# A change to a kernel

A Trainium2 kernel in raw Bass. Each change is traced through the code before it is run; then its result is given, and at the end why.

## The inputs

From the reference program:

~~~python
D_MODEL = 1024
BATCH = 1
SEQ = 512
DEPTH = 1
CHUNK = 64
Q_BLOCK = 128
SB_HEADS = 8
SB_HD = 64
SB_DIM = SB_HEADS * SB_HD
ML_HEADS = 4
ML_HD = 128
ML_DIM = ML_HEADS * ML_HD
CONV_W = 4
MEM_LEN = 256
MEM_HEADS = 4
MEM_HD = 128
MEM_DIM = MEM_HEADS * MEM_HD
N_BRANCH = 3
N_KEYS = 128
N_EXPERTS = N_KEYS * N_KEYS
PEER_HEADS = 8
PEER_QDIM = 256
PEER_HALF = PEER_QDIM // 2
PEER_TOPK = 16
PEER_BLOCK = 128
EPS = 1e-6
IN_COLS = 3 * SB_DIM + 3 * ML_DIM + 2 * ML_HEADS + ML_DIM + MEM_DIM + N_BRANCH * D_MODEL
kernel_name = "hybrid_stickbreak_mlstm_memxattn_peer"
_drawn_inputs = setup_inputs
def setup_inputs(seed: int = 0) -> dict:
    key = jax.random.key(seed)
    ks = jax.random.split(key, 26)
    def nrm(k, shape, scale):
        return jax.random.normal(k, shape, jnp.float32) * scale
    L = DEPTH
    return {
        "x": nrm(ks[0], (BATCH, SEQ, D_MODEL), 1.0),
        "mem": nrm(ks[1], (BATCH, MEM_LEN, D_MODEL), 1.0),
        "g_mix": 1.0 + nrm(ks[2], (L, D_MODEL), 0.1),
        "w_in": nrm(ks[3], (L, D_MODEL, IN_COLS), D_MODEL ** -0.5),
        "b_igate": nrm(ks[4], (L, ML_HEADS), 0.1),
        "b_fgate": 3.0 + nrm(ks[5], (L, ML_HEADS), 0.5),
        "conv_w": nrm(ks[6], (L, CONV_W, 2 * ML_DIM), 0.5),
        "conv_b": nrm(ks[7], (L, 2 * ML_DIM), 0.02),
        "ml_norm_g": 1.0 + nrm(ks[8], (L, ML_HD), 0.1),
        "mem_norm_g": 1.0 + nrm(ks[9], (L, D_MODEL), 0.1),
        "w_mem_kv": nrm(ks[10], (L, D_MODEL, 2 * MEM_DIM), D_MODEL ** -0.5),
        "q_norm_g": 1.0 + nrm(ks[11], (L, MEM_HD), 0.1),
        "k_norm_g": 1.0 + nrm(ks[12], (L, MEM_HD), 0.1),
        "w_sb_o": nrm(ks[13], (L, SB_DIM, D_MODEL), SB_DIM ** -0.5),
        "w_ml_o": nrm(ks[14], (L, ML_DIM, D_MODEL), ML_DIM ** -0.5),
        "w_mem_o": nrm(ks[15], (L, MEM_DIM, D_MODEL), MEM_DIM ** -0.5),
        "b_gate": nrm(ks[16], (L, N_BRANCH * D_MODEL), 0.1),
        "w_out": nrm(ks[17], (L, D_MODEL, D_MODEL), D_MODEL ** -0.5),
        "g_ffn": 1.0 + nrm(ks[18], (L, D_MODEL), 0.1),
        "w_peer_q": nrm(ks[19], (L, D_MODEL, PEER_HEADS * PEER_QDIM), D_MODEL ** -0.5),
        "peer_k1": nrm(ks[20], (L, PEER_HEADS, N_KEYS, PEER_HALF), PEER_HALF ** -0.5),
        "peer_k2": nrm(ks[21], (L, PEER_HEADS, N_KEYS, PEER_HALF), PEER_HALF ** -0.5),
        "peer_u": nrm(ks[22], (L, N_EXPERTS, D_MODEL), D_MODEL ** -0.5),
        "peer_v": nrm(ks[23], (L, N_EXPERTS, D_MODEL), 0.5),
    }
def setup_inputs(seed=0):
    import zlib
    import numpy as np
    out = dict(_drawn_inputs(seed))
    spreads = {}
    factors = {'b_igate': 64.0, 'conv_b': 3.348, 'q_norm_g': 3.16, 'k_norm_g': 3.259}
    for name, (base, spread) in spreads.items():
        noise = np.random.default_rng([zlib.crc32(name.encode()), seed]).standard_normal(out[name].shape)
        drawn = base * np.exp(spread * noise) if base else spread * noise
        out[name] = __import__('jax').numpy.asarray(drawn.astype(out[name].dtype))
    for name, factor in factors.items():
        out[name] = (out[name] * factor).astype(out[name].dtype)
    return out
~~~

## The kernel

This version passes the check below. Parts that the changes do not touch are left out, as marked.

~~~python
from contextlib import ExitStack
import concourse.bass as bass
import numpy as np
from concourse import mybir
F32 = mybir.dt.float32
F32R = mybir.dt.float32r
BF16 = mybir.dt.bfloat16
U32 = mybir.dt.uint32
ALU = mybir.AluOpType
ACT = mybir.ActivationFunctionType
AX = mybir.AxisListType
P = 128
T = 512
TT = T // P
D = 1024
KD = D // P
# ... lines 17 to 21 left out
HD = 128
BANK = 512
# ... lines 24 to 46 left out
I_T, I_IF, I_N, I_KV, I_G, I_BR, I_OUT, I_PQ = 0, 16, 17, 33, 41, 65, 77, 85
# ... lines 48 to 52 left out
def gate_bank(m):
    return 6 if m == GATE_ASIDE else 7
DVE_LOW = (0, I_IF + 1) + tuple(I_KV + d for d in (1, 2, 4, 5, 7, 8, 10, 11)) + (I_PQ - 1,)
MIX_LOW = len(DVE_LOW) - 1
def gate_at(m):
    return I_KV + 2 + 3 * m if m < GATES_IN_KV else I_G + m
def weights_of(n):
    if n in KV_AT:
        n = I_KV + KV_AT.index(n)
# ... lines 62 to 67 stand in the diff
    if isinstance(value, int) and value <= 0:
        return
    eng.wait_ge(sem, value)
def build(nc, A, out, gates_dram, pre_dram, acts_dram):
    ctx = ExitStack()
    with ctx:
        def sb(name, cols, dt=F32, rows=P):
            return ctx.enter_context(nc.sbuf_tensor(name, [rows, cols], dt))
# ... lines 76 to 82 left out
        cols = sb("cols", NCOLS)
# ... lines 84 to 115 left out
        wf_raw = carve("wf_raw", 50192, KD * MLH)
# ... lines 117 to 167 left out
        xs3 = xs.rearrange("p (t d) -> p t d", d=D)
# ... lines 169 to 171 left out
        xr4 = parts(xT_r, KD, T)
        mr4 = parts(memT_r, KD, MEM)
        gr4 = parts(merged_r, KD, T)
        hr4 = parts(hT_r, KD, T)
        h3 = h_res.rearrange("p (t d) -> p t d", d=D)
        hs3 = h_scaled.rearrange("p (t d) -> p t d", d=D)
        xa3 = x_again.rearrange("p (t d) -> p t d", d=D)
        raw3 = w_raw.rearrange("p (s c) -> p s c", c=D)
        wr4 = w_r.rearrange("p (s w c) -> p s w c", s=2, w=2)
        projT3 = projT.rearrange("p (g t) -> p g t", t=T)
        mergedT3 = mergedT.rearrange("p (g t) -> p g t", t=T)
        qryT3 = qryT.rearrange("p (g t) -> p g t", t=T)
# ... lines 184 to 233 left out
        as3 = act_stage.rearrange("p (s t) -> p s t", t=T)
        ai3 = act_in.rearrange("p (s t) -> p s t", t=T)
        stage4 = stage.rearrange("p (s k t) -> p s k t", s=2, t=BLK)
        e_bf = e_rows.bitcast(BF16).rearrange("p (n t) -> p n t", t=T)
        oh_tiles = [o.bitcast(BF16).rearrange("p (n a k t) -> p n a k t", n=n, a=GT // PAIR, t=PAIR)[:, i]
                    for o, n in zip(onehots, (13, 6, 6)) for i in range(n)]
        oh_spare = oh_tiles.pop(12)
        iota3 = iota_exp.bitcast(BF16).rearrange("p (k t) -> p k t", t=PAIR)
        ps = ctx.enter_context(nc.psum_tensor("ps", [P, 8 * BANK], F32))
        def bank(b, n=1):
            return ps[:, b * BANK:(b + n) * BANK]
        const_set, const_made = sem("const_set"), sem("const_made")
        max_out, max_in, if_in, f_row = sem("max_out"), sem("max_in"), sem("if_in"), sem("f_row")
        if_low, f_sum = sem("if_low"), sem("f_sum")
        params_in, keys_in, xa_in = sem("params_in"), sem("keys_in"), sem("xa_in")
        x_in = [sem(f"x_in{i}") for i in range(TT)]
        mem_in = sem("mem_in")
        squared, rooted, scaled = sem("squared"), sem("rooted"), sem("scaled")
        turned, xT_hi, xT_out, memT_hi, memT_out = (
            sem("turned"), sem("xT_hi"), sem("xT_out"), sem("memT_hi"), sem("memT_out"))
        act_step, dve_step, pool_step = sem("act_step"), sem("dve_step"), sem("pool_step")
        w_in = [sem(f"w_in{s}") for s in range(4)]
        w_hi_ready, w_lo_ready, item_done = sem("w_hi_ready"), sem("w_lo_ready"), sem("item_done")
        w_lo_dve, w_one_hi = sem("w_lo_dve"), sem("w_one_hi")
        h_half, h_biased = sem("h_half"), sem("h_biased")
        proj_out, n_out, pq_out, h_out, out_tile = sem("proj_out"), sem("n_out"), sem("pq_out"), sem("h_out"), sem("out_tile")
# ... lines 260 to 280 left out
        h_rooted, h_normed, hT_done, hT_hi, hT_out = (
            sem("h_rooted"), sem("h_normed"), sem("hT_done"), sem("hT_hi"), sem("hT_out"))
        score_done, score_out, score_used = sem("score_done"), sem("score_out"), sem("score_used")
# ... lines 284 to 298 left out
        def wait_low_w(eng, n, made_by_dve=1):
            if isinstance(n, int):
                made_by_dve = sum(d < n for d in DVE_LOW)
            if isinstance(n, int) and n in DVE_LOW:
                eng.wait_ge(w_lo_dve, made_by_dve + 1)
            elif not isinstance(n, int) or n >= 0:
                eng.wait_ge(w_lo_ready, n + (1 - made_by_dve))
        def wait_low_u(eng, n):
            if isinstance(n, int) and n < N_TOP:
                at_least(eng, u_lo, n + 1)
# ... lines 309 to 312 left out
        def _(pool):
# ... lines 314 to 334 left out
            def low_ws(base, count):
                def four(o, m):
                    for q in range(m):
                        n = base + q
                        pool.wait_ge(w_hi_ready, o * 4 + n)
                        pool.tensor_tensor(wr4[:, n % 2, 1, :], raw3[:, n % 4, :], wr4[:, n % 2, 0, :].bitcast(F32),
                                           ALU.subtract).then_inc(w_lo_ready, 1)
                if count >= 4:
                    with pool.Fori(0, count // 4) as o:
# ... lines 344 to 348 left out
            pool.tensor_copy(wr4[:, 1, 0, :], raw3[:, 1, :]).then_inc(w_one_hi, 1)
            pool.wait_ge(w_one_hi, 1)
            pool.tensor_tensor(wr4[:, 1, 1, :], raw3[:, 1, :], wr4[:, 1, 0, :].bitcast(F32),
                               ALU.subtract).then_inc(w_lo_ready, 1)
            low_ws(2, I_IF - 2)
            pool.wait_ge(w_hi_ready, I_IF)
            raw_k = raw3[:, I_IF % 4, :].rearrange("p (k c) -> p k c", c=P)
            hi_k = wr4[:, I_IF % 2, 0, :].rearrange("p (k c) -> p k c", c=P)
# ... lines 357 to 366 left out
            low_ws(I_G + 18, I_PQ - 1 - I_G - 18)
            low_ws(I_PQ, 1)
            pool.wait_ge(h_normed, 2 * TT)
            low_ws(I_PQ + 1, ITEMS - I_PQ - 1)
            pool.wait_ge(w_lo_ready, ITEMS - len(DVE_LOW))
# ... lines 372 to 378 left out
        def _(sp):
            for i in range(TT):
                sp.dma_start(xs3[:, i, :], A["x"][i * P:(i + 1) * P, :]).then_inc(x_in[i], 16)
            def load_item(n, s, skip=0, made_by_dve=1):
                wait_low_w(sp, n - 4, made_by_dve)
                w = weights_of(n) if isinstance(n, int) else n + skip
                sp.dma_start(raw3[:, s, :], A["w"][w]).then_inc(w_in[s], 16)
            load_item(0, 0)
            sp.dma_start(cols[:, :], A["cols"]).then_inc(params_in, 16)
# ... lines 388 to 395 left out
            with sp.Fori(2, I_IF // 4) as i:
# ... lines 397 to 400 left out
            with sp.Fori((I_IF + 8) // 4, (I_KV - 1) // 4) as i:
# ... lines 402 to 420 left out
            def load_pre(p):
                at_least(sp, br_used if p < 8 else gated, 2 * p - (6 if p < 8 else 14))
# ... lines 423 to 429 left out
            def load_items(first, last, made_by_dve):
                with sp.Fori((first - I_OUT) // 4, (last - I_OUT) // 4) as i:
                    for s in range(4):
                        load_item(i * 4 + (I_OUT + s), (I_OUT + s) % 4, 1, made_by_dve)
            load_items(I_OUT, I_PQ, MIX_LOW)
            for n in range(I_PQ, I_PQ + 4):
                load_item(n, n % 4)
            sp.wait_ge(h_out, 2 * TT)
            sp.dma_start(keysT3, A["keysT"]).then_inc(keys_in, 16)
            load_items(I_PQ + 4, ITEMS, len(DVE_LOW))
            def load_u(n, s):
                if not isinstance(n, int) or n >= 4:
                    wait_low_u(sp, n - 4)
                sp.dma_start(u_raw[s], A["u"][n]).then_inc(u_in[s], 16)
            def load_v(n, s):
                at_least(sp, v_lo, n - 3)
# ... lines 446 to 450 left out
            def load_g(c, s):
                at_least(sp, w_full, (c - 1) * CH)
                for b in range(0, NBLK, NBLK // 2):
                    part_of_g(c, s, b)
            def load_act(n, s):
                at_least(sp, w_full, n - 3)
                sp.dma_start(ai3[:, s, :], acts_dram[n]).then_inc(act_back[s], 16)
            sp.wait_ge(item_done, I_OUT)
            for n in range(2):
                load_u(n, n)
            sp.wait_ge(hT_done, KD)
# ... lines 462 to 482 left out
            with sp.Fori(1, NBLK // 4) as j:
# ... lines 484 to 512 left out
            with sp.Fori(1, NCH // 2 - 1) as j:
# ... lines 514 to 519 left out
                sp.dma_start(out[t * P:(t + 1) * P, :], h3[:, t, :]).then_inc(stored, 16)
            for h in range(2):
                c_ = slice(h * BANK, (h + 1) * BANK)
                sp.wait_ge(flushed, TT + h)
                sp.dma_start(out[(TT - 1) * P:TT * P, c_], h3[:, TT - 1, c_]).then_inc(stored, 16)
            sp.wait_ge(stored, 16 * (TT + 1))
        @block.tensor
        def _(pe):
            def turn(dst, src, rows_=P):
# ... lines 529 to 539 stand in the diff
                ins.then_inc(item_done, 1)
            def n_item(n, s, j, b0, act, tiles, landed=None):
                take_item(n)
                for k in range(2):
                    if landed is not None:
                        pe.wait_ge(landed, (2 * j + k) // 2 + 1)
                    for t in range(tiles):
                        for ww, wa in PARTS:
                            ins = pe.matmul(bank(b0 + t), act[:, wa, 2 * j + k, t * P:(t + 1) * P],
                                            wr4[:, s, ww, k * BANK:(k + 1) * BANK],
                                            start=j == 0 and k == 0 and ww + wa == 0,
                                            stop=j == 3 and k == 1 and ww == 1, skip_group_check=True)
                ins.then_inc(item_done, 1)
            pe.wait_ge(const_set, CONSTS)
            pe.wait_ge(const_made, 4)
            for i in range(WARM_TURNS):
                turn(bank(7)[:, 0:P], ident[:, :])
            for i in range(TT):
                pe.wait_ge(scaled, i + 1)
                for k in range(KD):
# ... lines 560 to 567 stand in the diff
                    ins = turn(bank(4 + k // 2)[:, (k % 2 * MT + i) * P:(k % 2 * MT + i + 1) * P],
                               mems3[:, i, k * P:(k + 1) * P])
                ins.then_inc(turned, 1)
            with pe.Fori(1, I_IF // 4) as i:
                for s in range(4):
                    pe.wait_ge(proj_out, i * 4 + (s - 3))
                    t_item(i * 4 + s, s % 2, s, xr4)
            pe.wait_ge(proj_out, I_IF - 3)
            take_item(I_IF)
            pe.wait_ge(if_low, 1)
            for k in range(KD):
                for wa in range(2):
                    ins = pe.matmul(bank(0), wr4[:, I_IF % 2, 0, k * P:(k + 1) * P], xr4[:, wa, k, :],
                                    start=k == 0 and wa == 0, stop=k == KD - 1 and wa == 1)
            ins.then_inc(item_done, 1)
            for b in range(4):
                if b == 0:
                    pe.wait_ge(memT_out, KD)
# ... lines 586 to 590 left out
                for j in range(4):
                    n = I_N + 4 * b + j
                    n_item(n, n % 2, j, 4 * (1 - b % 2), xr4, TT)
            pe.wait_ge(n_out, 3 * TT)
            def gate_item(m):
                at_least(pe, pre_out, m - (m == GATE_ASIDE))
                n = gate_at(m)
                t_item(n, n % 2, gate_bank(m), xr4)
# ... lines 599 to 609 left out
            def turn_rows():
                pe.wait_ge(thr_made, 1)
                pe.wait_ge(y_out, PAIRS - 1)
                for i, r in enumerate((r_a, r_m)):
                    for t in range(TT):
                        at = (i * TT + t) * 4
                        ins = turn(bank(6)[:, at:at + 4], r[:, t * P:(t + 1) * P], 4)
                ins.then_inc(cols_turned, 1)
            def causal(s, kt, q0=None):
                q0 = kt if q0 is None else q0
                at = s * 3 * BANK + CAUSAL_AT[kt] + (q0 - kt) * P
                return ps[:, at:at + T - q0 * P]
            def part(buf, kt, q0=None, q1=TT):
                q0 = kt if q0 is None else q0
                return buf[:, CAUSAL_AT[kt] + (q0 - kt) * P:CAUSAL_AT[kt] + (q1 - kt) * P]
            def half(h):
                return slice(SBD * h, SBD * h + SBD)
            def sb_scores(p):
                at_least(pe, a_ready, 2 * p)
                for kt in range(TT):
                    for h in range(2):
                        pe.matmul(causal(h, kt), projT3[half(h), 4 + p, kt * P:(kt + 1) * P],
                                  projT3[half(h), p, kt * P:T], start=kt != 3, stop=False, skip_group_check=True)
# ... lines 633 to 648 left out
            def sb_values(p):
                pe.wait_ge(a_ready, 2 * p + 2)
                at_least(pe, y_out, p)
                for kt in range(TT):
                    for h in range(2):
                        ins = pe.matmul(bank(6)[half(h), kt * P:T], sb_v3[:, kt, (2 * p + h) * SBD:(2 * p + h + 1) * SBD],
# ... lines 655 to 672 left out
            def ml_scores(h):
                at_least(pe, num_out, h - 1)
# ... lines 675 to 695 left out
            for h in range(NH):
                for t in range(TT):
                    ins = turn(bank(h)[:, t * P:(t + 1) * P], mem_q3[:, t, h * HD:(h + 1) * HD])
                ins.then_inc(qkT_done, 1)
            for h in range(NH):
                for t in range(MT):
                    ins = turn(bank(4 + h // 2)[:, (h % 2 * MT + t) * P:(h % 2 * MT + t + 1) * P],
# ... lines 703 to 706 left out
            def mem_scores(h):
                at_least(pe, mexp_ready, h - 1)
# ... lines 709 to 716 left out
            def turn_ml():
                pe.wait_ge(ml_normed, 1)
                pe.wait_ge(mexp_ready, NH)
                for h in range(MLH):
                    for t in range(TT):
                        ins = turn(bank(h)[:, t * P:(t + 1) * P], y_ml4[:, t, h, :])
                    ins.then_inc(mlT_done, 1)
            for h in range(NH):
                pe.wait_ge(mp_ready, h + 1)
                at_least(pe, mpT_out, h)
                for m in range(MT):
                    for t in range(TT):
                        ins = turn(bank(4 + m)[:, t * P:(t + 1) * P],
# ... lines 730 to 738 left out
                at_least(pe, my_out, h)
# ... lines 740 to 743 left out
            def branch(b):
                pe.wait_ge(y_lo, b + 1)
                for i in range(4):
                    n, b0 = I_BR + i, 2 * i
                    take_item(b * 4 + n, MIX_LOW)
                    if isinstance(b, int) and b == 0:
# ... lines 750 to 752 left out
                    for e in range(2):
                        for k in range(4):
                            for ww, wa in PARTS:
                                at = (wa * 4 + k) * T
                                act = y_r[:, at:at + T] if isinstance(b, int) else y_r[:, bass.ds(b * 8 * T + at, T)]
                                ins = pe.matmul(bank(b0 + e), wr4[:, n % 2, ww, (e * 4 + k) * P:(e * 4 + k + 1) * P],
                                                act, start=k == 0 and ww + wa == 0, stop=k == 3 and ww == 1)
                    ins.then_inc(item_done, 1)
            branch(0)
            with pe.Fori(1, 3) as b:
                branch(b)
            for b in range(2):
                pe.wait_ge(br_used, 20 + 4 * b)
                for j in range(4):
                    n = I_OUT + 4 * b + j
                    if n < I_PQ - 2:
                        n_item(n, n % 2, j, 4 * b, gr4, TT, landed=m_lo if b == 0 else None)
            def out_part(j, t):
                n = I_OUT + 4 + j
                for k in range(2):
                    for ww, wa in PARTS:
                        ins = pe.matmul(bank(4 + t), gr4[:, wa, 2 * j + k, t * P:(t + 1) * P],
                                        wr4[:, n % 2, ww, k * BANK:(k + 1) * BANK],
                                        start=False, stop=j == 3 and k == 1 and ww == 1, skip_group_check=True)
                return ins
            take_item(I_PQ - 2)
            out_part(2, 0)
            out_part(2, 1)
            take_item(I_PQ - 1)
            out_part(3, 0).then_inc(out_tile, 1)
            out_part(3, 1).then_inc(out_tile, 1)
            out_part(2, 2)
            out_part(2, 3).then_inc(item_done, 1)
            out_part(3, 2).then_inc(out_tile, 1)
            out_part(3, 3).then_inc(item_done, 1)
            def turn_h(t, half):
                pe.wait_ge(h_normed, 2 * t + half + 1)
                for k in range(4 * half, 4 * half + 4):
                    if t == 0 and half:
                        pe.wait_ge(h_out, TT + k - 3)
                    ins = turn(bank(k)[:, t * P:(t + 1) * P], hs3[:, t, k * P:(k + 1) * P])
                    if t == TT - 1:
                        ins.then_inc(hT_done, 1)
            turn_h(0, 0)
            turn_h(1, 0)
            turn_h(0, 1)
            turn_h(1, 1)
            for t in range(2, TT):
                turn_h(t, 0)
                turn_h(t, 1)
            def key_scores(g, s):
                pe.wait_ge(pq_out, g + 1)
                at_least(pe, score_out, g - 1)
                for t in range(TT):
                    ins = pe.matmul(bank(4 + s % 2)[:, t * P:(t + 1) * P], qryT3[:, s, t * P:(t + 1) * P],
                                    keysT3[:, g, :] if isinstance(g, int) else keysT[:, bass.ds(g * NKEYS, NKEYS)],
                                    start=True, stop=True)
                ins.then_inc(score_done, 1)
# ... lines 811 to 826 stand in the diff
                at_least(pe, list_out, t)
                for n in range(3):
                    ins = turn(bank(2)[:, n * P:(n + 1) * P], lists[t % 2].out[:, n, :])
                ins.then_inc(list_turned, 1)
            def up(n, s, first=0, last=16):
                for i in range(first, last):
                    k, w = i // 2, i % 2
                    if i == 0:
                        wait_low_u(pe, n)
                        at_least(pe, gelu_done, n - 1)
                    ins = pe.matmul(bank(s % 2), u2[s][:, w, k * P:(k + 1) * P], x2[:, k, :] if w else hr4[:, 0, k, :],
                                    start=i == 0, stop=i == 15, skip_group_check=True)
                if last == 16:
# ... lines 840 to 847 left out
            def down_tile(n, s, order=(0, 1, 2, 3)):
                pe.wait_ge(v_lo, n + 1)
                pe.wait_ge(w_lo, n + 1)
                for q in order:
                    if isinstance(n, int) and n == 0 and q == 0:
                        pe.wait_ge(gelu_done, NKEYS)
                    ins = down(s, q, start=isinstance(n, int) and n == 0)
                ins.then_inc(down_done, 1)
            pe.wait_ge(x2_made, KD)
# ... lines 857 to 860 left out
            def gate_group(g, s):
                pe.wait_ge(oh_ready, g + 1)
                at_least(pe, gate_out, g if s % 4 == 0 else g - 2)
# ... lines 864 to 877 left out
            with pe.Fori(1, NBLK // 4) as j:
# ... lines 879 to 885 left out
            with pe.Fori(1, NCH - 1) as c:
                for s in range(CH):
                    down_tile(c * CH + s, s)
            def landed(s):
                pe.wait_ge(v_lo, NKEYS - CH + 1 + s)
                pe.wait_ge(w_lo, NKEYS - CH + 1 + s)
            landed(0)
            for q in range(TT):
                down(0, q)
            for q in range(TT - 1):
                for s in range(1, CH):
                    if q == 0:
                        landed(s)
# ... lines 899 to 908 left out
        def _(act):
# ... lines 910 to 920 left out
            for dst, src in ((tri_r, neg_tri[:, :]), (ones_r, neg_ones[:, :]), (ident_bf, ident[:, :]), (mask_bf, mask)):
                act.activation(dst, src, ACT.Copy).then_inc(sb_consts, 1)
            def root_x(i):
                act.activation(roots[:, i:i + 1], sums[:, i:i + 1], ACT.Sqrt, bias=eps_col[:, :],
                               scale=1.0 / D).then_inc(rooted, 1)
            def square_x(i):
                act.wait_ge(x_in[i], 16)
                link(act.activation(work[:, 0:D], xs3[:, i, :], ACT.Square, accum_out=sums[:, i:i + 1]))
# ... lines 929 to 935 left out
            def mem_norm():
                act.wait_ge(mem_in, 16)
                for i in range(MT):
                    link(act.activation(work[:, 0:D], mems3[:, i, :], ACT.Square, accum_out=sums[:, TT + i:TT + i + 1]))
                act.activation(roots[:, TT:S_Q], sums[:, TT:S_Q], ACT.Sqrt, bias=eps_col[:, :],
                               scale=1.0 / D).then_inc(rooted, 1)
            def high_w(n, q):
                act.wait_ge(w_in[q], (n // 4 + 1) * 16 if isinstance(n, int) else n * 4 + (16 - 4 * q))
                at_least(act, item_done, n - 1)
                act.activation(wr4[:, q % 2, 0, :], raw3[:, q, :], ACT.Copy).then_inc(w_hi_ready, 1)
            high_w(0, 0)
            act.wait_ge(params_in, 32)
            for k in range(KD):
                act.wait_ge(turned, k + 1)
                act.activation(xr4[:, 0, k, :], bank(k), ACT.Copy,
                               scale=cols[:, C_MIX + k:C_MIX + k + 1]).then_inc(xT_hi, 1)
            for n in range(4):
                act.wait_ge(item_done, n + 1)
                act.activation(projT3[:, n, :], bank(n), ACT.Copy, scale=SBD ** -0.5).then_inc(proj_out, 1)
                high_w(n + 2, (n + 2) % 4)
                if n == 0:
                    mem_norm()
            def project(i, last=False):
                for s in range(4):
                    act.wait_ge(item_done, i * 4 + (s + 1))
                    act.activation(projT[:, bass.ds((i * 4 + s) * T, T)], bank(s), ACT.Copy).then_inc(proj_out, 1)
                    if last and s == 2:
                        act.wait_ge(if_in, 16)
                        act.wait_ge(w_in[I_IF % 4], (I_IF // 4 + 1) * 16)
                        link(act.activation(raw3[:, I_IF % 4, :].rearrange("p (k c) -> p k c", c=P)[:, :, 32:32 + MLH],
                                            wf_raw.rearrange("p (k c) -> p k c", c=MLH), ACT.Copy))
                    high_w(i * 4 + (s + 2), (s + 2) % 4)
            with act.Fori(1, I_IF // 4 - 1) as i:
                project(i)
            project(I_IF // 4 - 1, last=True)
            high_w(I_N + 1, (I_N + 1) % 4)
            act.wait_ge(item_done, I_N)
            for dst, at in ((r_zero, 32), (r_f, 96), (r_max, 64)):
                act.activation(dst, bank(0)[at:at + MLH, :], ACT.Copy).then_inc(f_row, 1)
            act.wait_ge(f_sum, 1)
            link(act.activation(r_abs, r_zero, ACT.Abs, bias=bif[:, 1:2]))
            link(act.activation(r_abs, r_abs, ACT.Exp, scale=-1.0))
            high_w(I_N + 2, (I_N + 2) % 4)
            act.activation(r_abs, r_abs, ACT.Ln, bias=1.0).then_inc(if_ln, 1)
            for b in range(4):
                for j in range(4):
                    n = I_N + 4 * b + j + 2
                    if n > I_N + 2:
                        high_w(n, n % 4)
# ... lines 985 to 988 left out
            for n in range(I_KV + 2, gate_at(2) + 4):
                high_w(n, n % 4)
            act.wait_ge(qk_squared, 2)
            act.activation(roots[:, S_Q:S_ML], sums[:, S_Q:S_ML], ACT.Sqrt, bias=eps_col[:, :],
                           scale=1.0 / HD).then_inc(qk_rooted, 1)
            high_w(I_G + 4, (I_G + 4) % 4)
            high_w(I_G + 5, (I_G + 5) % 4)
            def region(s):
                return ps[:, s * 3 * BANK:s * 3 * BANK + CAUSAL]
            def ln_pair(p):
# ... lines 999 to 1001 left out
                for h in range(2):
                    act.wait_ge(act_step, steps[0] - 1)
                    step(act.activation(lk[h], lk[h], ACT.Exp, scale=-1.0))
# ... lines 1005 to 1007 left out
            def hi_part(h):
                act.wait_ge(*((keep_ready, h + 1) if h < 2 else (keep_summed, h - 1)))
                act.activation(lkr[0][h % 2], lk[h % 2], ACT.Copy).then_inc(keep_hi, 1)
            def exp_part(h):
                act.wait_ge(suffix_done, h + 1)
                at_least(act, y_done, h // 2)
                act.activation(aw[h % 2], region(h % 2), ACT.Exp).then_inc(a_ready, 1)
            def high_ws(*ns):
                for n in ns:
                    high_w(n, n % 4)
            act.activation(roots[:, 61:62], eps_col[:, :], ACT.Exp)
            for p in range(PAIRS):
# ... lines 1020 to 1027 left out
                if p == 0:
                    act.wait_ge(rows_made, 1)
                    act.activation(r_m, r_m, ACT.Exp, scale=-1.0).then_inc(thr_made, 1)
            for h in range(MLH):
                act.wait_ge(d_ready, h + 1)
                act.activation(ew[h], ew[h], ACT.Exp, scale=-1.0).then_inc(e_ready, 1)
# ... lines 1034 to 1037 left out
            act.activation(roots[:, S_ML:S_H], sums[:, S_ML:S_H], ACT.Sqrt, bias=eps_col[:, :],
                           scale=1.0 / HD).then_inc(ml_rooted, 1)
            high_ws(I_G + 22)
            act.wait_ge(qk_normed, 1)
            for h in range(NH):
                act.wait_ge(qkT_done, h + 1)
                act.activation(mem_qT3[:, h, :], bank(h), ACT.Copy, scale=qg_scaled[:, 0:1]).then_inc(qkT_out, 1)
            act.wait_ge(qkT_done, NH + 1)
            act.activation(mem_kT, bank(4, 2), ACT.Copy, scale=cols[:, C_KG:C_KG + 1]).then_inc(qkT_out, 1)
            act.wait_ge(y_out, PAIRS)
            act.activation(y_r[:, 0:2048], y_sbT, ACT.Copy).then_inc(y_hi, 1)
            high_ws(I_G + 23)
            def mem_exp(h):
                act.wait_ge(mmax_ready, h + 1)
                at_least(act, mpT_done, h - 1)
# ... lines 1053 to 1061 left out
            for h in range(NH):
                act.wait_ge(mpT_done, h + 1)
                at_least(act, my_done, h - 1)
                act.activation(probsT[:, h % 2, :, :], bank(4, 2).rearrange("p (m t) -> p m t", t=T),
                               ACT.Copy).then_inc(mpT_out, 1)
# ... lines 1067 to 1070 left out
            for h in range(MLH):
                act.wait_ge(mlT_done, h + 1)
                act.activation(yT[1][:, h, :], bank(h), ACT.Copy, scale=cols[:, C_MLG:C_MLG + 1]).then_inc(mlT_out, 1)
            act.wait_ge(mlT_out, MLH)
            act.activation(y_r[:, 4096:6144], y_mlT, ACT.Copy).then_inc(y_hi, 1)
            act.wait_ge(my_out, NH)
            act.wait_ge(y_lo, 2)
            act.activation(y_r[:, 8192:10240], y_memT, ACT.Copy).then_inc(y_hi, 1)
# ... lines 1079 to 1081 left out
            def merged_hi(q):
                act.wait_ge(gated, 10 + 2 * q)
                act.activation(merged_r[:, q * D:(q + 1) * D], mergedT[:, q * D:(q + 1) * D], ACT.Copy).then_inc(m_hi, 1)
            for p in range(12):
                high_w(I_BR + p + 2, (I_BR + p + 2) % 4)
# ... lines 1087 to 1093 left out
            def square_h(b, t):
                c_ = S_H + 4 * (1 - b) + t
                act.wait_ge(h_out, b * TT + t + 1)
                return act.activation(junk[:, 0:BANK], h3[:, t, b * BANK:(b + 1) * BANK], ACT.Square,
                                      accum_out=sums[:, c_:c_ + 1])
            for n in range(I_OUT + 2, I_PQ):
                high_w(n, n % 4)
                if n == I_OUT + 6:
                    for t in range(TT - 1):
                        link(square_h(0, t))
                    square_h(0, TT - 1).then_inc(h_half, 1)
                    link(act.activation(roots[:, 60:61], eps_col[:, :], ACT.Sqrt))
            act.wait_ge(h_biased, 1)
            for t in range(TT):
                c_ = slice(S_H + t, S_H + t + 1)
                link(square_h(1, t))
                act.activation(roots[:, c_], sums[:, c_], ACT.Sqrt, bias=sums[:, S_H + 8 + t:S_H + 9 + t],
# ... lines 1111 to 1119 stand in the diff
            def score_copy(g, s):
                act.wait_ge(score_done, g + 1)
                at_least(act, score_used, g - 1)
                act.activation(sc3[:, s % 2, :], bank(4 + s % 2), ACT.Copy).then_inc(score_out, 1)
            def high_u(n, s):
# ... lines 1125 to 1150 stand in the diff
            def gate_exp(t):
                act.wait_ge(cand_top, t + 1)
                act.activation(lists[t % 2].gate, lists[t % 2].gate, ACT.Exp).then_inc(cand_exp, 1)
            high_u(2, 2)
            for n in range(N_TOP):
                gelu(n, n % 4)
                if n < N_TOP - 1:
                    high_u(n + 3, (n + 3) % 4)
                if n in EXP_AFTER:
                    gate_exp(EXP_AFTER.index(n))
            def gate_copy(g, i):
                act.wait_ge(gate_done, g + 1)
                act.activation(stage4[:, i // 4 % 2, :, (i % 4) * GT:(i % 4 + 1) * GT],
                               bank(2 + 2 * (i % 4 % 3), 2).rearrange("p (q k) -> p k q", k=NKEYS),
                               ACT.Copy).then_inc(gate_out, 1)
            def gate_blocks(j):
                for b in range(4):
                    at_least(act, block_stored[b % 2], j * 32 + (b // 2) * 16)
                    n = j * PER_BLOCK + (N_TOP + 3 * b)
                    for i in range(4 * b, 4 * b + 4):
                        gate_copy(j * 16 + i, i)
                        if i % 4 == 1:
                            high_u(n + 2, (3 * b + 2) % 4)
                    gelu(n, 3 * b % 4)
                    high_u(n + 3, (3 * b + 3) % 4)
                    gelu(n + 1, (3 * b + 1) % 4)
                    high_u(n + 4, (3 * b + 4) % 4)
# ... lines 1178 to 1181 left out
            with act.Fori(1, NBLK // 4) as j:
                gate_blocks(j)
            def prepare(n, s):
                act.wait_ge(v_in[s], (n - s) * 4 + 16 if isinstance(n, int) else n * 4 + (16 - 4 * s))
                at_least(act, down_done, n - 3)
                act.activation(v2[s][:, 0, :], vr[:, s, :], ACT.Copy, scale=KEEP).then_inc(v_hi, 1)
                act.wait_ge(w_full, n + 1)
                act.activation(w2[:, s, 0, :], wf[:, s % 2, :], ACT.Copy, scale=1.0 / SPREAD).then_inc(w_hi, 1)
            act.wait_ge(gate_done, T // GT)
            high_u(N_GATE + 2, (N_GATE + 2) % 4)
            for n in range(N_GATE, NKEYS):
                gelu(n, n % 4)
                if n + 3 < NKEYS:
                    high_u(n + 3, (n + 3) % 4)
# ... lines 1196 to 1199 left out
            with act.Fori(1, NCH) as c:
# ... lines 1201 to 1203 left out
        def _(dve):
# ... lines 1205 to 1212 left out
            dve.scalar_tensor_tensor(out=work[:, D:2 * D], in0=xs3[:, 1, :], scalar=1.0, in1=xs3[:, 1, :], op0=ALU.mult,
                                     op1=ALU.mult, accum_out=sums[:, 1:2]).then_inc(squared, 1)
            def low_w(n):
                dve.wait_ge(w_hi_ready, max(n, 1))
                dve.tensor_tensor(wr4[:, n % 2, 1, :], raw3[:, n % 4, :], wr4[:, n % 2, 0, :].bitcast(F32),
                                  ALU.subtract).then_inc(w_lo_dve, 1)
            for i in range(TT):
                dve.wait_ge(rooted, i + 1)
                link(dve.reciprocal(rstd[:, i:i + 1], roots[:, i:i + 1]))
                dve.tensor_scalar(xs3[:, i, :], xs3[:, i, :], rstd[:, i:i + 1], None, ALU.mult).then_inc(scaled, 1)
            low_w(0)
            dve.wait_ge(params_in, 32)
            dve.tensor_scalar(qg_scaled[:, :], cols[:, C_QG:C_QG + 1], HD_SCALE, None, ALU.mult).then_inc(q_scaled, 1)
            for k in range(KD):
                dve.wait_ge(xT_hi, k + 1)
                dve.scalar_tensor_tensor(out=xr4[:, 1, k, :], in0=bank(k), scalar=cols[:, C_MIX + k:C_MIX + k + 1],
                                         in1=xr4[:, 0, k, :].bitcast(F32), op0=ALU.mult,
                                         op1=ALU.subtract).then_inc(xT_out, 1)
            dve.wait_ge(rooted, TT + 1)
            link(dve.reciprocal(rstd[:, TT:S_Q], roots[:, TT:S_Q]))
            for i in range(MT):
                dve.tensor_scalar(mems3[:, i, :], mems3[:, i, :], rstd[:, TT + i:TT + i + 1], None,
                                  ALU.mult).then_inc(scaled, 1)
            for k in range(KD):
                g_ = cols[:, C_MEM + k:C_MEM + k + 1]
                dve.wait_ge(turned, KD + k // 2 * 2 + 2)
                src = bank(4 + k // 2)[:, k % 2 * MEM:(k % 2 + 1) * MEM]
                dve.tensor_scalar(mr4[:, 0, k, :], src, g_, None, ALU.mult).then_inc(memT_hi, 1)
                dve.wait_ge(memT_hi, k + 1)
                dve.scalar_tensor_tensor(out=mr4[:, 1, k, :], in0=src, scalar=g_,
                                         in1=mr4[:, 0, k, :].bitcast(F32), op0=ALU.mult,
                                         op1=ALU.subtract).then_inc(memT_out, 1)
            def conv(g):
                dve.wait_ge(proj_out, 8 + g + 1)
                at_least(dve, silu_done, g - 1)
                x_, y_ = projT3[:, 8 + g, :], conv_out[:, g % 2, :]
                w = [cols[:, C_CONVW + g * 4 + k:C_CONVW + g * 4 + k + 1] for k in range(4)]
                link(dve.tensor_scalar(y_, x_, w[3], cols[:, C_CONVB + g:C_CONVB + g + 1], ALU.mult, ALU.add))
# ... lines 1251 to 1271 left out
            for b in range(4):
                conv(2 * b)
                conv(2 * b + 1)
                dve.wait_ge(item_done, I_N + 4 * b + 4)
# ... lines 1276 to 1289 left out
            def take_gate(m):
                dve.wait_ge(item_done, gate_at(m) + 1)
                at_least(dve, pre_stored[m % 2], m // 2 * 16)
                dve.tensor_scalar(pre_stage[:, (m % 2) * T:(m % 2 + 1) * T], bank(gate_bank(m)),
                                  cols[:, C_BGATE + m:C_BGATE + m + 1], None, ALU.add).then_inc(pre_out, 1)
            def take_kv(t):
                dve.wait_ge(item_done, KV_AT[4 * (t // MT) + 3] + 1)
# ... lines 1297 to 1445 left out
            def gate_branch(b, i):
                dve.wait_ge(item_done, b * 4 + (I_BR + i + 1))
                dve.wait_ge(sig_done, b * 4 + (i + 1))
                for e in range(2):
                    g = 2 * i + e
                    g_ = gate_s3[:, i, e * T:(e + 1) * T]
                    dve.tensor_tensor(mergedT3[:, g, :] if b == 0 else g_, bank(g), g_, ALU.mult).then_inc(br_used, 1)
                if b == 0:
                    return
                for e in range(2):
                    g = 2 * i + e
                    g_, m_ = gate_s3[:, i, e * T:(e + 1) * T], mergedT3[:, g, :]
                    dve.wait_ge(br_used, b * 8 + (g + 1))
                    dve.tensor_tensor(m_, m_, g_, ALU.add).then_inc(gated, 1)
# ... lines 1460 to 1472 left out
            def add_x(b, t):
                c_ = slice(b * BANK, (b + 1) * BANK)
                dve.tensor_tensor(h3[:, t, c_], bank(4 * b + t), xa3[:, t, c_], ALU.add).then_inc(h_out, 1)
            def norm_h(t):
# ... lines 1477 to 1479 left out
                for b in range(2):
                    half = slice(b * BANK, (b + 1) * BANK)
                    dve.tensor_scalar(hs3[:, t, half], h3[:, t, half], rstd[:, c_], None, ALU.mult).then_inc(h_normed, 1)
            dve.wait_ge(item_done, I_OUT + 4)
# ... lines 1484 to 1488 left out
            low_w(I_PQ - 1)
            for t in range(TT):
                if t < TT - 1:
                    dve.wait_ge(out_tile, t + 1)
                else:
                    dve.wait_ge(item_done, I_OUT + 8)
                add_x(1, t)
                if t == 1:
                    norm_h(0)
                    norm_h(1)
            norm_h(2)
            norm_h(3)
            for k in range(KD):
                g_ = cols[:, C_FFN + k:C_FFN + k + 1]
                dve.wait_ge(hT_hi, k + 1)
                dve.scalar_tensor_tensor(out=hr4[:, 1, k, :], in0=bank(k), scalar=g_, in1=hr4[:, 0, k, :].bitcast(F32),
                                         op0=ALU.mult, op1=ALU.subtract).then_inc(hT_out, 1)
            for k in range(KD):
                dve.wait_ge(hT_out, k + 1)
                dve.scalar_tensor_tensor(out=x2[:, k, :], in0=hr4[:, 1, k, :].bitcast(F32), scalar=SPREAD,
                                         in1=hr4[:, 0, k, :].bitcast(F32), op0=ALU.mult,
                                         op1=ALU.add).then_inc(x2_made, 1)
            def top16(vals, idx, width, src, src2):
                n = len(vals)
                def at(x, g):
                    return x[:, g * width:(g + 1) * width]
                for g in range(n):
# ... lines 1516 to 1595 left out
            def one_hots(g, i):
                s, t0 = i % 8, g * GT
                at_least(dve, gate_done, g - 7)
# ... lines 1599 to 1604 left out
                at_least(dve, oh_ready, g)
# ... lines 1606 to 1613 left out
            def four_hots(g, i, low, behind=1):
                for d in range(4):
                    one_hots(g + d, i + d)
                    if d == behind:
                        low()
            def gate_blocks(j, last=4):
                for b in range(last):
# ... lines 1621 to 1626 left out
            with dve.Fori(1, NBLK // 4 - 1) as j:
# ... lines 1628 to 1631 left out
            def prepare_four(c, par, first=0, last=CH):
                for s in range(first, last):
# ... lines 1634 to 1637 left out
                    at_least(dve, w_lo, n - 1)
# ... lines 1639 to 1656 left out
            with dve.Fori(1, NCH // 2) as j:
# ... lines 1658 to 1668 left out
def layouts(I):
    def f(n):
        return np.asarray(I[n])
    def cols(v):
# ... lines 1673 to 1683 left out
    par = [cols(f("g_mix")[0]), cols(f("mem_norm_g")[0]), cols(f("g_ffn")[0]), cols(f("b_gate")[0]), conv_w,
           cols(f("conv_b")[0]), cols(f("ml_norm_g")[0]), cols(f("q_norm_g")[0]), cols(f("k_norm_g")[0])]
# ... lines 1686 to 1692 left out
    L = {
        "x": f("x")[0], "mem": f("mem")[0], "cols": np.concatenate(par, axis=1),
# ... lines 1695 to 1700 left out
        "u": f("peer_u")[0].reshape(NKEYS, NKEYS, KD, P).transpose(1, 3, 2, 0).reshape(NKEYS, P, D),
# ... lines 1702 to 1718 left out
~~~

## The check

Each version is built for the chip and then run in the instruction-level simulator with its race detector on. The run must end, and the outputs must be finite and agree with the reference within bounds. A version can fail by a data race, a semaphore race, a deadlock, NaN or inf, wrong values, a read of memory that it has not written, or a refusal by the build. The simulator fills memory that was never written with NaN and refuses most reads of bytes that still belong to an earlier tile.

## Change 1, to the kernel above

~~~diff
--- before.py
+++ after.py
@@ -62,6 +62,7 @@
     elif I_KV <= n < I_G + GATES_IN_KV:
         n = I_G + (n - I_KV - 2) // 3
     return n + 1 if n > I_IF else n
+SCORES_AFTER = {1: (0,), 3: (1, 2), 5: (3, 4), 7: (5, 6), 9: (7, 8), 11: (9, 10), 13: (11, 12), 14: (13,), 15: (14,)}
 EXP_AFTER, TURN_AFTER = (10, 20, 31, 44), (20, 33, 45, 52)
 C_MIX, C_MEM, C_FFN, C_BGATE, C_CONVW, C_CONVB, C_MLG, C_QG, C_KG, NCOLS = 0, 8, 16, 24, 48, 80, 88, 89, 90, 91
 def at_least(eng, sem, value):
@@ -529,11 +530,25 @@
                 return pe.transpose(dst, src, ident[0:rows_, 0:rows_])
             def take_item(n, made_by_dve=1):
                 wait_low_w(pe, n, made_by_dve)
-            def t_item(n, s, b, act, landed=None, made_by_dve=1):
+            def first_item(n, act, high, low):
+                pe.wait_ge(w_hi_ready, max(n, 1))
+                for k in range(KD + 1):
+                    if k < KD:
+                        pe.wait_ge(high, k + 1)
+                        pe.matmul(bank(0), wr4[:, n % 2, 0, k * P:(k + 1) * P], act[:, 0, k, :],
+                                  start=k == 0, stop=False)
+                        if k == 0:
+                            take_item(n)
+                        pe.matmul(bank(0), wr4[:, n % 2, 1, k * P:(k + 1) * P], act[:, 0, k, :],
+                                  start=False, stop=False)
+                    if k:
+                        pe.wait_ge(low, k)
+                        ins = pe.matmul(bank(0), wr4[:, n % 2, 0, (k - 1) * P:k * P], act[:, 1, k - 1, :],
+                                        start=False, stop=k == KD)
+                ins.then_inc(item_done, 1)
+            def t_item(n, s, b, act, made_by_dve=1):
                 take_item(n, made_by_dve)
                 for k in range(KD):
-                    if landed is not None:
-                        pe.wait_ge(landed, k + 1)
                     for ww, wa in PARTS:
                         ins = pe.matmul(bank(b), wr4[:, s, ww, k * P:(k + 1) * P], act[:, wa, k, :],
                                         start=k == 0 and ww + wa == 0, stop=k == KD - 1 and ww == 1)
@@ -560,8 +575,9 @@
                     ins = turn(bank(k)[:, i * P:(i + 1) * P], xs3[:, i, k * P:(k + 1) * P])
                     if i == TT - 1:
                         ins.then_inc(turned, 1)
-            for n in range(4):
-                t_item(n, n % 2, n, xr4, landed=xT_out if n == 0 else None)
+            first_item(0, xr4, xT_hi, xT_out)
+            for n in range(1, 4):
+                t_item(n, n % 2, n, xr4)
             pe.wait_ge(scaled, TT + MT)
             for k in range(KD):
                 for i in range(MT):
@@ -811,16 +827,19 @@
             for n in range(4):
                 if n:
                     pe.wait_ge(hT_out, n + 1)
-                t_item(I_PQ + n, (I_PQ + n) % 2, n, hr4, landed=hT_out if n == 0 else None)
+                if n:
+                    t_item(I_PQ + n, (I_PQ + n) % 2, n, hr4)
+                else:
+                    first_item(I_PQ, hr4, hT_hi, hT_out)
                 if n == 1:
                     pe.wait_ge(keys_in, 16)
-                if n:
-                    key_scores(n - 1, n - 1)
-            with pe.Fori(1, 4) as i:
-                for s in range(4):
-                    pe.wait_ge(pq_out, i * 4 + (s - 3))
-                    t_item(i * 4 + (I_PQ + s), (I_PQ + s) % 2, s, hr4, made_by_dve=len(DVE_LOW))
-                    key_scores(i * 4 + (s - 1), (s - 1) % 4)
+                for g in SCORES_AFTER.get(n, ()):
+                    key_scores(g, g)
+            for n in range(4, 16):
+                pe.wait_ge(pq_out, n - 3)
+                t_item(I_PQ + n, (I_PQ + n) % 2, n % 4, hr4)
+                for g in SCORES_AFTER.get(n, ()):
+                    key_scores(g, g % 4)
             key_scores(15, 3)
             def turn_lists(t):
                 pe.wait_ge(list_ready, t + 1)
@@ -1111,9 +1130,8 @@
                                scale=1.0 / D).then_inc(h_rooted, 1)
                 if t == 1:
                     high_w(I_PQ, I_PQ % 4)
+            high_w(I_PQ + 1, (I_PQ + 1) % 4)
             for k in range(KD):
-                if k == 2:
-                    high_w(I_PQ + 1, (I_PQ + 1) % 4)
                 act.wait_ge(hT_done, k + 1)
                 g_ = cols[:, C_FFN + k:C_FFN + k + 1]
                 act.activation(hr4[:, 0, k, :], bank(k), ACT.Copy, scale=g_).then_inc(hT_hi, 1)
@@ -1125,26 +1143,23 @@
                 act.wait_ge(u_in[s], (n - s) * 4 + 16 if isinstance(n, int) else n * 4 + (16 - 4 * s))
                 at_least(act, u_done, n - 3)
                 act.activation(u2[s][:, 0, :], u_raw[s], ACT.Copy, scale=KEEP).then_inc(u_hi, 1)
-            def queries(i, last=False):
-                for s in range(4):
-                    act.wait_ge(item_done, i * 4 + (I_PQ + s + 1))
-                    at_least(act, score_done, i * 4 + (s - 3))
-                    act.activation(qryT3[:, s, :], bank(s), ACT.Copy).then_inc(pq_out, 1)
-                    if not last or s < 2:
-                        high_w(i * 4 + (I_PQ + s + 2), (I_PQ + s + 2) % 4)
-                    if last and s == 2:
-                        high_u(0, 0)
-                    if not (isinstance(i, int) and i == 0 and s == 0):
-                        score_copy(i * 4 + (s - 1), s - 1)
-            queries(0)
-            with act.Fori(1, 3) as i:
-                queries(i)
+            def query(n):
+                act.wait_ge(item_done, I_PQ + n + 1)
+                at_least(act, score_done, n - 3)
+                act.activation(qryT3[:, n % 4, :], bank(n % 4), ACT.Copy).then_inc(pq_out, 1)
+                if n < 14:
+                    high_w(I_PQ + n + 2, (I_PQ + n + 2) % 4)
+                if n == 14:
+                    high_u(0, 0)
+                for g in SCORES_AFTER.get(n, ()):
+                    score_copy(g, g)
             def gelu(n, s):
                 act.wait_ge(u_done, n + 1)
                 if not isinstance(n, int) or n >= 4:
                     act.wait_ge(act_stored[s], (n - s) * 4 if isinstance(n, int) else n * 4 - 4 * s)
                 act.activation(as3[:, s, :], bank(s % 2), ACT.Gelu).then_inc(gelu_done, 1)
-            queries(3, last=True)
+            for n in range(16):
+                query(n)
             act.wait_ge(item_done, ITEMS)
             high_u(1, 1)
             score_copy(15, 15)
~~~

### Trace

1. Diff in order.
   - New table `SCORES_AFTER`.
   - New PE helper `first_item(n, act, high, low)`: writes `bank(0)`, reads both halves of `wr4` slot `n % 2` and both halves of the activation, and waits on `w_hi_ready`, `high`, the low weight semaphore and `low`.
   - `t_item` loses `landed`.
   - Item 0 becomes `first_item(0, xr4, xT_hi, xT_out)`, and items 1 to 3 keep `t_item`.
   - The query items become `first_item(I_PQ, hr4, hT_hi, hT_out)` plus static loops to 15. Key scores follow the table (banks 4 and 5, `qryT3` slots 0 to 3).
   - ACT: `high_w(I_PQ + 1)` moves ahead of the eight `hT_hi` copies. `queries` becomes `query(n)`, with `score_copy` by the table.

2. Weights in `first_item`. For n = 0 it waits `w_hi_ready >= 1`, and ACT's first increment is `high_w(0, 0)`. For n = I_PQ it waits `w_hi_ready >= I_PQ`. Item 1's high part is signalled by `w_one_hi` instead, so item n >= 2 carries count n, as `low_ws` also uses (`o * 4 + n`). The high half is therefore present. The low half comes after `take_item(n)`: for n = 0, 0 is in `DVE_LOW`, so this is `w_lo_dve >= 1`, made by `low_w(0)`. For I_PQ it is `w_lo_ready >= I_PQ + 1 - len(DVE_LOW)`, the same count as before. The weights close.

3. Accumulation in `first_item`. At k = 0 comes hi*hi with `start=True`, then lo*hi; at k = 1 hi*hi, lo*hi, then hi weight 0 times low activation 0. At k = 7 the product for 6 follows, and at k = 8 only the product for 7 with `stop=True`. That gives three products per k and 24 in all. `start` appears once. If `PARTS` is the usual three terms, the sums match; its definition is left out.

4. Activations in `first_item`. The high half at k is read after `high >= k+1`, and the low half k-1 after `low >= k`. Both have the right writer: ACT's `xr4[:, 0, k, :]` with `xT_hi`, and DVE's `xr4[:, 1, k, :]` with `xT_out`. The operand bytes close.

5. Output bank. Who else still uses `bank(0)` when the first matmul issues? The turns put `xs3` chunk k into `bank(k)[:, i * P:(i + 1) * P]` for four i, so chunk 0 fills all 512 columns of `bank(0)`. ACT reads it: `act.activation(xr4[:, 0, k, :], bank(k), ...).then_inc(xT_hi, 1)`. DVE then does `dve.wait_ge(xT_hi, k + 1)` and `scalar_tensor_tensor(out=xr4[:, 1, k, :], in0=bank(k), ...).then_inc(xT_out, 1)`. At k = 0 DVE reads `bank(0)` after `xT_hi` reaches 1.

6. PE in `first_item(0, ...)` at k = 0 waits `w_hi_ready >= 1` and `pe.wait_ge(high, 1)`, that is `xT_hi >= 1`, then `pe.matmul(bank(0), ..., start=k == 0)`. So the same increment releases both DVE's read of `bank(0)` and PE's overwrite of it. Does another wait separate them? `take_item(0)` stands after that first matmul, and its `w_lo_dve` increment comes from `low_w(0)`, which DVE issues before its xT loop, so it says nothing of the read. The first `pe.wait_ge(low, k)` is at k = 1, after four matmuls into the bank. Nothing orders the pair. The deleted line was `pe.wait_ge(landed, k + 1)` with `landed=xT_out`, which at k = 0 held the first matmul until DVE had read `bank(0)`.

7. What this gives on the machine: a TensorE write and a VectorE read in the same bank and the same quadrants at once. The Trainium skill's PSUM page says this raises a collision error and hands the reader wrong data, with no hardware arbitration. Even without overlap in time, a matmul landing first replaces transposed x by a partial sum, so low half 0 could be wrong. Other k are safe: DVE reads banks 1 to 7, while PE writes only `bank(0)` in this item, and items 1 to 3 come after `low >= 8`.

8. The second use has the same shape. `turn_h` puts chunk 0 of h in `bank(0)`, ACT copies it under `hT_hi`, and DVE waits `hT_hi >= 1` and reads `in0=bank(k)`. PE in `first_item(I_PQ, hr4, hT_hi, hT_out)` writes `bank(0)` after `hT_hi >= 1`. `w_hi_ready >= I_PQ` is met by ACT's weight copy before the turned copies. The same pair is unordered again.

9. Score schedule, for deadlock. Trip n = 1: `key_scores(0)` wants `pq_out >= 1`, given by `query(0)`. Trip 3: scores 1 and 2 want `pq_out` 2 and 3 and `score_out` 0 and 1; `query(1)` copied score 0. Trip 5: scores 3 and 4 want `score_out` 2 and 3; copies 1 and 2 follow `query(3)`. Trip 13: scores 11 and 12 want 10 and 11; copies 9 and 10 are in `query(11)`. Trip 14: score 13 wants 12, given by copy 11 in `query(13)`. Trip 15: score 14 wants 13, given by copy 12. Last: score 15 wants `pq_out` 16 and `score_out` 14, given by copy 13 in `query(14)`. No PE wait looks at a later ACT instruction.

10. Slots. `query(n)` overwrites slot n % 4 after `score_done >= n - 3`, so score n-4 is complete. At n = 5 this is 2, reached after trip 3; at n = 7 it is 4, reached after trip 5; at n = 15 it is 12, reached after trip 13. Banks 4 and 5 first take scores after `low >= 8`, so their transposes have been read. The score side closes, with the DVE consumer's lines left out.

11. The moved `high_w(I_PQ + 1)` wants `item_done >= I_PQ`, which PE reaches before its h turns, and an SP load that waits only on item I_PQ - 3. It does not wait for anything behind itself.

12. Weighing: the score reordering and weight waits hold. The overwrite of `bank(0)` against DVE's read is unordered on every schedule, and is met first at item 0, early in the kernel. Any wrong values would follow from that pair. The forecast is that the race detector reports a data race on PSUM `bank(0)`.

Verdict before the run: it fails with a data race (chance of passing: 4 in 100).

### Result

The version failed with a data race.

~~~text
PsumBankConflict: PSUM bank conflict (core 0): PE WRITE(ps) and the earlier DVE READ(ps) both use PSUM bank 0, partitions 0-31, and nothing orders them: the earlier instruction is DVE instruction #13 and engine PE is only synchronized with DVE instructions through #10.
Prior Instruction I-9137 : DVE TensorScalarPtr wait:S[xT_hi]>=1 out=[dt.float32r@xT_r_set+4096:[[8192, 128], [1, 512]]] in=[dt.float32@ps_set:[[4096, 128], [1, 512]], dt.float32@cols_set:[[91, 128], [1, 1]], dt.float32@xT_r_set:[[8192, 128], [1, 512]]] op0=AluOpType.mult reverse0=False op1=AluOpType.subtract reverse1=False apply_transpose=False is_tensor_scalar_addr=False is_scalar_tensor_tensor=True is_tensor_tensor_scan=False negate_second_output=False  update:S[xT_out]++1
Current Instruction I-1713 :  PE Matmult wait:S[xT_hi]>=1 out=[dt.float32@ps_set:[[4096, 128], [1, 512]]] in=[dt.float32r@xT_r_set:[[8192, 128], [1, 512]], dt.float32r@w_r_set:[[4096, 128], [1, 128]]] start_tensor_calc=True stop_tensor_calc=False tile_size=(128, 128) tile_position=(0, 0) 
~~~

## Trying a fix

Steps 6 and 8 found this. PE's write to PSUM bank 0 and DVE instruction #13's read both start from `xT_hi` >= 1; PE knows DVE only through #10. One `low` wait before the first matmul mends items 0 and `I_PQ`, keeping the staggered halves.

~~~diff
--- before.py
+++ after.py
@@ -533,4 +533,5 @@
             def first_item(n, act, high, low):
                 pe.wait_ge(w_hi_ready, max(n, 1))
+                pe.wait_ge(low, 1)
                 for k in range(KD + 1):
                     if k < KD:
~~~

The first `xT_out` or `hT_out` increment comes with DVE's completed read of bank 0, so the overwrite now follows it in both items. DVE needs only the turned chunk and ACT's copy for that increment, neither of which waits for `first_item`, so no cycle arises. Later chunks use other banks. The score schedule counts out without a deadlock; the remaining risk is its consumer and buffer lines that are left out. Chance of passing: 90 in 100.

The patched version passed the check.

The run confirms that the wait orders the two accesses to bank 0 in item 0 and that both items pass; it was not run on a chip. The patch cures the fault. It gives up only the overlap of the four products before the first `low` wait in the loop, two each of chunks 0 and 1, with DVE's making of low half 0. In the forecast, "DVE needs only the turned chunk and ACT's copy" is too narrow: `low_w(0)` and `dve.wait_ge(params_in, 32)` also precede DVE's first read, though neither waits for `first_item`.

## Why change 1 failed

A TensorE write and a VectorE read on one PSUM bank and quadrant must be ordered by a wait. The Trainium skill's PSUM page says that such a collision raises an error and that colliding reads mostly return wrong data, so a chip could do both when the two overlap. Before the change, `landed=xT_out` held item 0's first matmul until DVE had read the bank, and `landed=hT_out` did so for item `I_PQ`.

The trace in hindsight. The verdict was right, and step 6 decided it. Step 8 named the same pair on `hT_hi`; the failing run did not reach it, and the patched version passes with one line that serves both items, though the h side was never tested alone. The score and slot counts of steps 9 and 10 recount correctly. The patched version keeps that schedule and passes, which supports them, though DVE's score consumer is left out. Step 3 rested on the left-out `PARTS`.

To carry over. When a wait on a bank's last reader is replaced by a finer wait on an earlier reader, check the destination bank as well as the operands: list every engine that still reads that PSUM bank and find the wait that puts the first matmul after each.
